# Overlapping the second half of the output projection with the first feed-forward matmuls, with new weight-slot assignments

A Trainium2 kernel in Tile, reviewed for correctness before it was run.

## The reference

~~~python
import jax, jax.numpy as jnp
from jax import lax
import numpy as np
D_MODEL = 1024
BATCH = 1
SEQ = 128
DEPTH = 1
DEC_BATCH = 1
DEC_SEQ = 512
PAST_LEN = 256
GRID_W = 64
D_MIX = D_MODEL
D_A = D_MIX // 2
D_B = D_MIX - D_A
H_A = 4
H_B = 4
DV_A = D_A // H_A
DK_A = DV_A // 2
DV_B = D_B // H_B
DK_B = DV_B // 2
R_ALPHA = 16
TAU_GLA = 16.0
CONV_K = 3
CHUNK = 64
D_FF = 4 * D_MODEL
EPS = 1e-6
SPLIT_SIZES = (H_A * DK_A, H_A * DK_A, D_A, D_A, 2 * R_ALPHA,
               H_B * DK_B, H_B * DK_B, D_B, D_B, 4 * H_B)
D_IN = sum(SPLIT_SIZES)
kernel_name = "hybrid_gla_mlstm_diffusion_step"
def rmsnorm(x, w):
    x32 = x.astype(jnp.float32)
    y = x32 * lax.rsqrt(jnp.mean(x32 * x32, axis=-1, keepdims=True) + EPS)
    return (y * w.astype(jnp.float32)).astype(x.dtype)
def head_rmsnorm(o, w):
    y = o * lax.rsqrt(jnp.mean(o * o, axis=-1, keepdims=True) + EPS)
    B, T, H, dv = o.shape
    return y.reshape(B, T, H * dv) * w.astype(jnp.float32)
def rev(a):
    return jnp.flip(a, axis=1)
def to_chunks(a):
    B, T, H = a.shape[:3]
    N = T // CHUNK
    if a.ndim == 4:
        return a.reshape(B, N, CHUNK, H, a.shape[-1]).transpose(1, 0, 3, 2, 4)
    return a.reshape(B, N, CHUNK, H).transpose(1, 0, 3, 2)
def from_chunks(o):
    N, B, H, L, d = o.shape
    return o.transpose(1, 0, 3, 2, 4).reshape(B, N * L, H, d)
def grid_dwconv(u, w, rows):
    B, T, C = u.shape
    img = u.reshape(B, rows, T // rows, C)
    out = lax.conv_general_dilated(img, w[:, :, None, :].astype(u.dtype), window_strides=(1, 1), padding='SAME',
                                   dimension_numbers=('NHWC', 'HWIO', 'NHWC'), feature_group_count=C)
    return out.reshape(B, T, C)
def gla_scan(q, k, v, g, S0):
    mask = jnp.tril(jnp.ones((CHUNK, CHUNK), dtype=bool))
    def step(S, inp):
        qc, kc, vc, gc = inp
        b = jnp.cumsum(gc, axis=2)
        diff = jnp.where(mask[:, :, None], b[:, :, :, None, :] - b[:, :, None, :, :], -jnp.inf)
        scores = jnp.einsum('bhtd,bhsd,bhtsd->bhts', qc, kc, jnp.exp(diff))
        o = jnp.einsum('bhts,bhsv->bhtv', scores, vc) + jnp.einsum('bhtd,bhdv->bhtv', qc * jnp.exp(b), S)
        bL = b[:, :, -1]
        S = jnp.exp(bL)[..., None] * S + jnp.einsum('bhsd,bhsv->bhdv', kc * jnp.exp(bL[:, :, None] - b), vc)
        return S, o
    S, o = lax.scan(step, S0.astype(jnp.float32), (to_chunks(q), to_chunks(k), to_chunks(v), to_chunks(g)))
    return from_chunks(o), S
def mlstm_scan(q, k, v, ig, lf, C0, n0, m0):
    mask = jnp.tril(jnp.ones((CHUNK, CHUNK), dtype=bool))
    def step(carry, inp):
        C, n, m = carry
        qc, kc, vc, ic, fc = inp
        F = jnp.cumsum(fc, axis=-1)
        D = jnp.where(mask, F[..., :, None] - F[..., None, :] + ic[..., None, :], -jnp.inf)
        inter = F + m[..., None]
        mt = jnp.maximum(inter, jnp.max(D, axis=-1))
        w_inter = jnp.exp(inter - mt)
        s = jnp.einsum('bhtd,bhsd->bhts', qc, kc) * jnp.exp(D - mt[..., None])
        num = jnp.einsum('bhts,bhsv->bhtv', s, vc) + w_inter[..., None] * jnp.einsum('bhtd,bhdv->bhtv', qc, C)
        den = jnp.sum(s, axis=-1) + w_inter * jnp.einsum('bhtd,bhd->bht', qc, n)
        h = num / jnp.maximum(jnp.abs(den), jnp.exp(-mt))[..., None]
        FL = F[..., -1]
        m_new = mt[..., -1]
        a = jnp.exp(FL + m - m_new)
        wk = jnp.exp(FL[..., None] - F + ic - m_new[..., None])
        C = a[..., None, None] * C + jnp.einsum('bhs,bhsd,bhsv->bhdv', wk, kc, vc)
        n = a[..., None] * n + jnp.einsum('bhs,bhsd->bhd', wk, kc)
        return (C, n, m_new), h
    f32 = jnp.float32
    (C, n, m), h = lax.scan(step, (C0.astype(f32), n0.astype(f32), m0.astype(f32)),
                            (to_chunks(q), to_chunks(k), to_chunks(v), to_chunks(ig), to_chunks(lf)))
    return from_chunks(h), C, n, m
def mixer(h, rows, S_gla, C_m, n_m, m_m, w_in, w_alpha2, b_alpha, b_mgate, conv_w, gnorm_a_w, gnorm_b_w, w_out):
    f32 = jnp.float32
    B, T, _ = h.shape
    z = h @ w_in
    qa, ka, va, ga, ra, qb, kb, vb, ob, gb = jnp.split(z, np.cumsum(SPLIT_SIZES)[:-1].tolist(), axis=-1)
    qa = qa.astype(f32).reshape(B, T, H_A, DK_A) * (DK_A ** -0.5)
    ka = ka.astype(f32).reshape(B, T, H_A, DK_A)
    va = va.astype(f32).reshape(B, T, H_A, DV_A)
    ra = ra.astype(f32).reshape(B, T, 2, R_ALPHA)
    loga = jax.nn.log_sigmoid(jnp.einsum('btzr,zrk->btzk', ra, w_alpha2.astype(f32)) + b_alpha.astype(f32)) / TAU_GLA
    loga = loga.reshape(B, T, 2, H_A, DK_A)
    oa_f, Sa_f = gla_scan(qa, ka, va, loga[:, :, 0], S_gla[:, 0])
    oa_b, Sa_b = gla_scan(rev(qa), rev(ka), rev(va), rev(loga[:, :, 1]), S_gla[:, 1])
    out_a = head_rmsnorm(oa_f + rev(oa_b), gnorm_a_w) * jax.nn.silu(ga.astype(f32))
    qk = jax.nn.silu(grid_dwconv(jnp.concatenate([qb, kb], axis=-1), conv_w, rows)).astype(f32)
    qb, kb = jnp.split(qk, 2, axis=-1)
    qb = qb.reshape(B, T, H_B, DK_B) * (DK_B ** -0.5)
    kb = kb.reshape(B, T, H_B, DK_B)
    vb = vb.astype(f32).reshape(B, T, H_B, DV_B)
    gates = gb.astype(f32).reshape(B, T, 4, H_B) + b_mgate.astype(f32)
    hb_f, C_f, n_f, m_f = mlstm_scan(qb, kb, vb, gates[:, :, 0], jax.nn.log_sigmoid(gates[:, :, 1]),
                                     C_m[:, 0], n_m[:, 0], m_m[:, 0])
    hb_b, C_b, n_b, m_b = mlstm_scan(rev(qb), rev(kb), rev(vb), rev(gates[:, :, 2]),
                                     rev(jax.nn.log_sigmoid(gates[:, :, 3])), C_m[:, 1], n_m[:, 1], m_m[:, 1])
    out_b = head_rmsnorm(hb_f + rev(hb_b), gnorm_b_w) * jax.nn.sigmoid(ob.astype(f32))
    out = jnp.concatenate([out_a, out_b], axis=-1).astype(h.dtype) @ w_out
    new_states = (jnp.stack([Sa_f, Sa_b], axis=1), jnp.stack([C_f, C_b], axis=1),
                  jnp.stack([n_f, n_b], axis=1), jnp.stack([m_f, m_b], axis=1))
    return out, new_states
def block(x, cond, rows, states, w_ada, b_ada, norm1_w, norm2_w, mix_params, w_ff1, w_ff2):
    mod = (jax.nn.silu(cond) @ w_ada + b_ada)[:, None, :]
    sh1, sc1, g1, sh2, sc2, g2 = jnp.split(mod.astype(x.dtype), 6, axis=-1)
    h = rmsnorm(x, norm1_w) * (1 + sc1) + sh1
    y, new_states = mixer(h, rows, *states, *mix_params)
    x = x + g1 * y
    h = rmsnorm(x, norm2_w) * (1 + sc2) + sh2
    x = x + g2 * (jnp.square(jax.nn.relu(h @ w_ff1)) @ w_ff2)
    return x, new_states
def setup_inputs(seed: int = 0) -> dict:
    key = jax.random.key(seed)
    ks = jax.random.split(key, 24)
    f32 = jnp.float32
    def nrm(k, shape, scale):
        return jax.random.normal(k, shape, f32) * scale
    gate_offset = jnp.array([0.0, 3.0, 0.0, 3.0], f32)[None, :, None]
    return {
        "x_prompt": nrm(ks[0], (BATCH, SEQ, D_MODEL), 1.0),
        "x_sample": nrm(ks[1], (DEC_BATCH, DEC_SEQ, D_MODEL), 1.0),
        "c": nrm(ks[2], (DEC_BATCH, D_MODEL), 1.0),
        "state_gla": nrm(ks[3], (DEC_BATCH, DEPTH, 2, H_A, DK_A, DV_A), 0.5),
        "state_mlstm_C": nrm(ks[4], (DEC_BATCH, DEPTH, 2, H_B, DK_B, DV_B), 0.5),
        "state_mlstm_n": jnp.abs(nrm(ks[5], (DEC_BATCH, DEPTH, 2, H_B, DK_B), 0.5)),
        "state_mlstm_m": nrm(ks[6], (DEC_BATCH, DEPTH, 2, H_B), 0.5),
        "c_ctx": nrm(ks[7], (D_MODEL,), 1.0),
        "w_ada": nrm(ks[8], (DEPTH, D_MODEL, 6 * D_MODEL), 0.5 * D_MODEL ** -0.5),
        "b_ada": nrm(ks[9], (DEPTH, 6 * D_MODEL), 0.02),
        "norm1_w": 1.0 + nrm(ks[10], (DEPTH, D_MODEL), 0.02),
        "norm2_w": 1.0 + nrm(ks[11], (DEPTH, D_MODEL), 0.02),
        "w_in": nrm(ks[12], (DEPTH, D_MODEL, D_IN), D_MODEL ** -0.5),
        "w_alpha2": nrm(ks[13], (DEPTH, 2, R_ALPHA, H_A * DK_A), R_ALPHA ** -0.5),
        "b_alpha": nrm(ks[14], (DEPTH, 2, H_A * DK_A), 0.1),
        "b_mgate": gate_offset + nrm(ks[15], (DEPTH, 4, H_B), 0.1),
        "conv_w": nrm(ks[16], (DEPTH, CONV_K, CONV_K, 2 * H_B * DK_B), 1.0 / CONV_K),
        "gnorm_a_w": 1.0 + nrm(ks[17], (DEPTH, D_A), 0.02),
        "gnorm_b_w": 1.0 + nrm(ks[18], (DEPTH, D_B), 0.02),
        "w_out": nrm(ks[19], (DEPTH, D_MIX, D_MODEL), D_MIX ** -0.5),
        "w_ff1": nrm(ks[20], (DEPTH, D_MODEL, D_FF), D_MODEL ** -0.5),
        "w_ff2": nrm(ks[21], (DEPTH, D_FF, D_MODEL), D_FF ** -0.5),
        "final_norm_w": 1.0 + nrm(ks[22], (D_MODEL,), 0.02),
    }
def reference(x_prompt, x_sample, c, state_gla, state_mlstm_C, state_mlstm_n, state_mlstm_m, c_ctx,
              w_ada, b_ada, norm1_w, norm2_w, w_in, w_alpha2, b_alpha, b_mgate, conv_w,
              gnorm_a_w, gnorm_b_w, w_out, w_ff1, w_ff2, final_norm_w):
    f32 = jnp.float32
    Bp = x_prompt.shape[0]
    rows_lat = x_sample.shape[1] // GRID_W
    zero_states = (jnp.zeros((Bp, 2, H_A, DK_A, DV_A), f32), jnp.zeros((Bp, 2, H_B, DK_B, DV_B), f32),
                   jnp.zeros((Bp, 2, H_B, DK_B), f32), jnp.zeros((Bp, 2, H_B), f32))
    xp = x_prompt
    xs = x_sample
    s_gla, s_C, s_n, s_m = [], [], [], []
    for l in range(DEPTH):
        mix_params = (w_in[l], w_alpha2[l], b_alpha[l], b_mgate[l], conv_w[l], gnorm_a_w[l], gnorm_b_w[l], w_out[l])
        xp, ctx_states = block(xp, c_ctx[None, :], 1, zero_states, w_ada[l], b_ada[l], norm1_w[l], norm2_w[l],
                               mix_params, w_ff1[l], w_ff2[l])
        s_gla.append(ctx_states[0]); s_C.append(ctx_states[1]); s_n.append(ctx_states[2]); s_m.append(ctx_states[3])
        cached = (state_gla[:, l], state_mlstm_C[:, l], state_mlstm_n[:, l], state_mlstm_m[:, l])
        xs, _ = block(xs, c, rows_lat, cached, w_ada[l], b_ada[l], norm1_w[l], norm2_w[l],
                      mix_params, w_ff1[l], w_ff2[l])
    y_prompt = rmsnorm(xp, final_norm_w)
    y_sample = rmsnorm(xs, final_norm_w)
    dt = x_prompt.dtype
    new_state_gla = jnp.stack(s_gla, axis=1).astype(dt)
    new_state_mlstm_C = jnp.stack(s_C, axis=1).astype(dt)
    new_state_mlstm_n = jnp.stack(s_n, axis=1).astype(dt)
    new_state_mlstm_m = jnp.stack(s_m, axis=1).astype(dt)
    return (y_prompt, y_sample, new_state_gla, new_state_mlstm_C, new_state_mlstm_n, new_state_mlstm_m)
_drawn_inputs = setup_inputs
def setup_inputs(seed=0):
    import zlib
    import numpy as np
    out = dict(_drawn_inputs(seed))
    spreads = {}
    factors = {'state_gla': 8.0,
     'state_mlstm_C': 8.0,
     'state_mlstm_n': 21.42,
     'state_mlstm_m': 8.0,
     'norm2_w': 6.131,
     'gnorm_a_w': 32.727,
     'gnorm_b_w': 40.258,
     'final_norm_w': 8.044}
    for name, (base, spread) in spreads.items():
        noise = np.random.default_rng([zlib.crc32(name.encode()), seed]).standard_normal(out[name].shape)
        drawn = base * np.exp(spread * noise) if base else spread * noise
        out[name] = __import__('jax').numpy.asarray(drawn.astype(out[name].dtype))
    for name, factor in factors.items():
        out[name] = (out[name] * factor).astype(out[name].dtype)
    return out
~~~

## The kernel before

This version passed the check below.

Parts that the change does not touch are left out, as marked.

~~~python
from contextlib import ExitStack
import numpy as np
import concourse.bacc as bacc
import concourse.bass as bass
import concourse.tile as tile
from concourse import mybir
from concourse._compat import with_exitstack
from concourse.bass_utils import run_bass_kernel_spmd
F32 = mybir.dt.float32
F32R = mybir.dt.float32r
BF16 = mybir.dt.bfloat16
U8 = mybir.dt.uint8
AF = mybir.ActivationFunctionType
ALU = mybir.AluOpType
PSUM = bass.MemoryType.PSUM
P = 128
D = 1024
NT = 5
T = NT * P
KT = D // P
EPS = 1e-6
SPANS = ((0, 384), (384, 640))
CONDS = ((0, 0, P), (1, P, T))
GW = 64
AHEAD = 2
ROWS = 8
NEG = -1.0e30
MAIN_SET = "natural_log_exp_and_others"
CB_COND, CB_N1, CB_N2, CB_BAL, CB_CONV, CB_GN, CB_BIG, CB_BFG, CB_M0, CB_BA, CB_FN, CB_SC, CB_SEL, CB_W = 0, 256, 264, 272, 276, 312, 320, 321, 322, 323, 371, 379, 381, 383
KB_ID, KB_LM, KB_W = 0, 128, 320
def const_blob():
    k = np.zeros((P, KB_W), np.float32)
    k[:, KB_ID:KB_ID + P] = np.eye(P)
    s32 = (np.arange(P) % 32)[:, None]
    t32 = np.arange(32)[None, :]
    for i, m in enumerate((1, 2, 4, 8, 16)):
        k[:, KB_LM + 32 * i:KB_LM + 32 * (i + 1)] = (s32 // (2 * m) == t32 // (2 * m)) & (s32 // m != t32 // m)
    k[:, KB_LM + 160:KB_LM + 192] = s32 == t32
    return k
@with_exitstack
def hybrid_step(ctx: ExitStack, tc: tile.TileContext, I, O):
# ... lines 42 to 47 left out
    dramp = ctx.enter_context(tc.tile_pool(name="dramp", bufs=1, space=bass.MemoryType.DRAM))
    const = ctx.enter_context(tc.tile_pool(name="const", bufs=1))
    hp = ctx.enter_context(tc.tile_pool(name="hp", bufs=1))
    stp = ctx.enter_context(tc.tile_pool(name="stp", bufs=2))
    whp = ctx.enter_context(tc.tile_pool(name="whp", bufs=3))
    wlp = ctx.enter_context(tc.tile_pool(name="wlp", bufs=3))
    sm = ctx.enter_context(tc.tile_pool(name="sm", bufs=4))
    pmx = ExitStack()
    pxx = ExitStack()
    pools = {"pm": pmx.enter_context(tc.tile_pool(name="pm", bufs=3, space=PSUM)),
             "px": pxx.enter_context(tc.tile_pool(name="pxs", bufs=3, space=PSUM, reuse_waits="tile"))}
    def bank(name):
        return pools["pm"].tile([P, 512], F32, tag="mm", name=name)
    def xbank(name):
        return pools["px"].tile([P, 512], F32, tag=pools.get("tag", "mx"), name=name)
    order = mybir.DependencyInfo(mybir.DependencyClass.NoSync, mybir.DependencyReason.DATA)
    tables = {"set": None, "users": []}
    def behind(late, early):
        tc.add_manual_dep(late, early.name, order, reason="issue order")
    def act(out, in_, func, **kw):
        ins = nc.scalar.activation(out, in_, func, **kw)
        if func in (AF.Exp, AF.Ln, AF.Silu, AF.Sigmoid):
            behind(ins.ins, tables["set"])
            tables["users"].append(ins.ins)
        return ins
    def act_set(name):
# ... lines 74 to 80 left out
    cb = const.tile([P, CB_W], F32, name="cb")
    kb = const.tile([P, KB_W], F32, name="kb")
    ident = kb[:, KB_ID:KB_ID + P]
    def split_l(dst, src, hi, eng=None):
        return (eng or dve).tensor_tensor(out=dst, in0=src, in1=hi.bitcast(F32), op=ALU.subtract)
    def slot(hp_, lp_):
        return lambda: (hp_.tile([P, 1024], F32R, tag="wh", name="wh"), lp_.tile([P, 1024], F32R, tag="wl", name="wl"))
    def pair_slot(pool, tag):
        def make():
            w = pool.tile([P, 2, 1024], F32R, tag=tag, name="w" + tag)
            return w[:, 0, :], w[:, 1, :]
        return make
    main = slot(whp, wlp)
    wpools = [main]
    gcol = [cb[:, CB_GN + k:CB_GN + k + 1] for k in range(KT)]
    todo = [(I["win0"][1][kk], None) for kk in range(2)]
    todo += [(I["win"][0, hf][kk], None) for hf in range(2) for kk in range(2)]
    todo += [(I["winc"][fh][kk], None) for fh in range(2) for kk in range(2)]
    todo += [(I["win"][blk, hf][kk], None) for blk in (1, 2, 3) for hf in range(2) for kk in range(2)]
    todo += [(I["wout"][n, t], gcol[2 * t:2 * t + 2]) for n in range(2) for t in range(4)]
    for f in range(32):
        todo.append((I["wff1"][f], None))
        if f % 4 == 0 and f > 0:
            todo += [(I["wff2"][f - 4 + i], None) for i in range(4)]
    todo += [(I["wff2"][28 + i], None) for i in range(4)]
    ready = []
    def fetch():
        src, scale = todo.pop(0)
        st = stp.tile([P, 1024], F32, tag="st", name="st")
        load(st, src)
        wh, wl = wpools[0]()
        if len(wpools) > 1:
            wpools.pop(0)
        if scale is None:
            act(wh, st, AF.Copy)
            split_l(wl, st, wh)
        else:
            n = 1024 // len(scale)
            for i, g in enumerate(scale):
                s = slice(n * i, n * (i + 1))
                act(wh[:, s], st[:, s], AF.Copy, scale=g)
                stt(out=wl[:, s], in0=st[:, s], scalar=g, in1=wh[:, s].bitcast(F32),
                    op0=ALU.mult, op1=ALU.subtract)
        ready.append((wh, wl))
    def weights():
        with tc.high_priority():
            while todo and len(ready) <= AHEAD:
                fetch()
        return ready.pop(0)
    def three(out, ah, al, bh, bl, start, stop):
        mm(out, lhsT=ah, rhs=bh, start=start, stop=False)
        mm(out, lhsT=ah, rhs=bl, start=False, stop=False)
        mm(out, lhsT=al, rhs=bh, start=False, stop=stop)
    def rstd(ss, n, width, name):
        v = sm.tile([P, width], F32, tag="rs_v%d" % width, name=name + "_v")
        ts(out=v, in0=ss, scalar1=1.0 / n, scalar2=EPS, op0=ALU.mult, op1=ALU.add)
        r = sm.tile([P, width], F32, tag="rs_r%d" % width, name=name + "_r")
        act(r, v, AF.Ln)
        act(r, r, AF.Exp, scale=-0.5)
        t = sm.tile([P, width], F32, tag="rs_t%d" % width, name=name + "_t")
# ... lines 141 to 144 left out
    def sum_mm(ps, parts, lo, hi, start=True, stop=True):
        for i, a in enumerate(parts):
            mm(ps[:, 0:hi - lo], lhsT=ones, rhs=a[:, lo:hi], start=start and i == 0, stop=stop and i == len(parts) - 1)
    def rstd_all(ps, r, v, t, lo, hi):
        n = hi - lo
# ... lines 150 to 156 left out
    eps = const.tile([P, 1], F32, name="eps")
    nc.gpsimd.memset(eps, EPS)
    ones = const.tile([P, P], F32, name="ones")
    nc.gpsimd.memset(ones, 1.0)
    twos = const.tile([P, 32], F32, name="twos")
    nc.gpsimd.memset(twos, 2.0)
    wz = const.tile([P, 512], BF16, name="wz")
    nc.gpsimd.memset(wz, 0.0)
    hH = hp.tile([P, KT, T], F32R, name="hH")
    hL = hp.tile([P, KT, T], F32R, name="hL")
    AB = const.tile([P, 6, KT, 2], F32, name="AB")
    SH1, SC1, G1, SH2, SC2, G2 = range(6)
    sc = const.tile([P, KT, 32], F32, name="sc")
    su = ExitStack()
    sup = su.enter_context(tc.tile_pool(name="sup", bufs=1, reuse_waits="tile"))
    wx = sup.tile([P, KT, 48], F32, name="wx")
    xT = sup.tile([P, KT, T], F32, name="xT")
# ... lines 174 to 179 left out
    wal0 = sup.tile([96, 512], F32, name="wal0")
    wal = const.tile([96, 512], F32R, name="wal")
# ... lines 182 to 184 left out
    b1c = const.tile([P, 2, KT], F32, name="b1c")
    for i, g in enumerate((SC1, SC2)):
        ts(out=b1c[:, i, :], in0=cb[:, CB_BA + 8 * g:CB_BA + 8 * g + 8], scalar1=1.0, scalar2=None, op0=ALU.add)
    jks = []
    for k in range(KT):
        jk = sup.tile([P, T], F32, tag="jk", bufs=4, name="jk")
        act(jk, xT[:, k, :], AF.Square)
        jks.append(jk)
        if k % 2 == 1:
            tt(out=jk, in0=jks[k - 1], in1=jk, op=ALU.add)
    r1 = sup.tile([P, T], F32, name="r1")
    v1 = sup.tile([P, T], F32, name="v1")
    sqt = sup.tile([P, T], F32, name="sqt")
    def modulate(src, k):
        tmp = sup.tile([P, T], F32, tag="mt", bufs=2, name="mt")
# ... lines 200 to 230 left out
    def feat_banks(name):
        a, b, c_ = bank(name + "a"), bank(name + "b"), bank(name + "c")
        return ((a[:, 0:384], c_[:, 0:256]), (b[:, 0:384], c_[:, 256:512]))
    def feat_flags(k, f, hf):
        return k == 0 and (hf == 0 or f == 0), k == KT - 1 and (hf == 0 or f == 1)
    wxs = sup.tile([P, KT, 112], F32R, name="wxs")
    nc.gpsimd.memset(wxs.bitcast(F32), 0.0)
    b0 = feat_banks("b0")
    bx = [pools["px"].tile([P, 512], F32, tag="bx%d" % i, bufs=1, name="bx%d" % i) for i in range(2)]
    w0 = []
    def ada_first(k):
        sts = []
        for r in range(2):
            st = sup.tile([P, 1024], F32, tag="sta", bufs=8, name="sta")
            load(st, I["ada0"][k, r])
            sts.append(st)
        if k == 0:
            load(wx, I["winx"])
        if k == 2:
            load(kb, I["consts"])
        if k % 2 == 0:
            q = k // 2
            st0 = sup.tile([P, 512], F32, tag="st0", bufs=2, name="st0")
            s = slice(512 * (q % 2), 512 * (q % 2) + 512)
            load(st0, I["win0"][0, q // 2, :, s])
            if q % 2 == 0:
                w0.append((whp.tile([P, 1024], F32R, tag="wh", name="wh0"),
                           wlp.tile([P, 1024], F32R, tag="wl", name="wl0")))
# ... lines 259 to 264 left out
    def ada_first_cols(k, pa):
        ada_cols(pa, ((SH1, k, 1), (SC1, k, 1)), sup.tile([P, 256], F32, tag="mr", bufs=2, name="mr"))
    def first_mm(k):
        wh0, wl0 = w0[k // 4]
        for i, (w, h) in enumerate(((wh0, hH), (wl0, hH), (wh0, hL))):
            for f in range(2):
                o = (k % 4) * 256 + f * P
                for hf, (lo, hi) in enumerate(SPANS):
                    first, last = feat_flags(k, f, hf)
                    mm(b0[f][hf], lhsT=w[:, o:o + P], rhs=h[:, k, lo:hi], start=first and i == 0, stop=last and i == 2)
# ... lines 275 to 277 left out
    def extra_mm(k):
        for hf, (lo, hi) in enumerate(SPANS):
            for hl in (0, 1) if k == 0 else (1, 0):
                m = 48 if hl else 112
                mm(bx[hf][0:m, 0:hi - lo], lhsT=wxs[:, k, 0:m], rhs=(hH, hL)[hl][:, k, lo:hi],
                   start=k == 0 and not hl, stop=k == KT - 1 and not hl)
    with tc.manual_schedule(engines={mybir.EngineType.PE}):
        keep_warm(16)
        sps = [xbank("ssq%d" % i) for i in range(2)]
        for k in range(1, KT, 2):
            for hf, (lo, hi) in enumerate(SPANS):
                sum_mm(sps[hf], (jks[k],), lo, hi, k == 1, k == KT - 1)
        for hf, (lo, hi) in enumerate(SPANS):
            rstd_all(sps[hf], r1, v1, sqt, lo, hi)
        pas = {}
# ... lines 293 to 315 left out
    def evac_qk(pair, p, both=False):
        for f in range(2):
            for hf, (lo, hi) in enumerate(SPANS):
                o, w = zqk[:, p, 1 - f, lo:hi], 0.125 if f == 0 else 1.0
                if both and hf == 1:
                    ts(out=o, in0=pair[f][hf], scalar1=w, scalar2=None, op0=ALU.mult)
                else:
                    act(o, pair[f][hf], AF.Copy, scale=w)
    with tc.high_priority():
        fetch()
        fetch()
    su.close()
    mix = ctx.enter_context(ExitStack())
    keep_st = ctx.enter_context(ExitStack())
    keep = keep_st.enter_context(tc.tile_pool(name="keep", bufs=1, side="right", reuse_waits="tile"))
    big = mix.enter_context(tc.tile_pool(name="big", bufs=1, reuse_waits="tile"))
    t2p = mix.enter_context(tc.tile_pool(name="t2p", bufs=8, reuse_waits="tile"))
    def t2(name, n=512, dt=F32):
        return t2p.tile([P, n], dt, tag="t2", name=name)
    zqk = keep.tile([P, 2, 2, T], F32, tag="P1", name="zqk")
    igT = big.tile([P, T], F32, tag="igT", name="igT")
    lfT = big.tile([P, T], F32, tag="lfT", name="lfT")
    for t_ in (igT, lfT):
        nc.gpsimd.memset(t_, 0.0)
    gr = big.tile([48, T], F32, tag="gr", name="gr")
    ras = big.tile([96, T], F32R, tag="E", bufs=3, name="ras")
    for hf, (lo, hi) in enumerate(SPANS):
        n = hi - lo
        act(gr[:, lo:hi], bx[hf][64:112, 0:n], AF.Copy)
# ... lines 345 to 348 left out
    evac_qk(b0, 0, True)
    pxx.close()
    pxx = ctx.enter_context(ExitStack())
    pools["px"] = pxx.enter_context(tc.tile_pool(name="px", bufs=4, space=PSUM, reuse_waits="tile"))
    pools["ada"] = pxx.enter_context(tc.tile_pool(name="pada", bufs=1, space=PSUM, reuse_waits="tile"))
# ... lines 354 to 356 left out
    g1m = keep.tile([P, 2, 512], F32, name="g1m")
    def ada_steps():
        for b in (2, 3, 0, 1):
            pa = pools["ada"].tile([P, 512], F32, tag="ada", name="ada2")
            for rnd in range(2):
                with tc.high_priority():
                    sts = []
                    for kk in range(2):
                        st = stp.tile([P, 1024], F32, tag="sta", name="sta2")
                        load(st, I["ada"][b, 2 * rnd + kk])
                        sts.append(st)
                    ada_mm(pa, rnd, sts)
                if rnd == 0:
# ... lines 370 to 379 left out
    def proj_feat(name, evac, mixin=False, part=h_part):
        acc = feat_banks(name)
        for kk in range(2):
            wh, wl = weights()
            for f in range(2):
                for hf, (lo, hi) in enumerate(SPANS):
                    for k4 in range(4):
                        k = 4 * kk + k4
                        o = k4 * 256 + f * P
                        bh, bl = part(k, lo, hi)
                        three(acc[f][hf], wh[:, o:o + P], wl[:, o:o + P], bh, bl, *feat_flags(k, f, hf))
            if mixin:
                next(ada_it, None)
        with tc.high_priority():
            evac(acc)
    def proj_half(name, evac, mixin=False):
        acc = [bank(name + "%d" % i) for i in range(3)]
        for kk in range(2):
            wh, wl = weights()
            for c in range(NT):
                o = acc[c // 2][:, 256 * (c % 2):256 * (c % 2) + 256]
                for k4 in range(4):
                    k = 4 * kk + k4
# ... lines 403 to 405 left out
            if mixin:
                next(ada_it, None)
        with tc.high_priority():
            for i in range(3):
                n = 2 if i < 2 else 1
                evac(2 * i, n, acc[i][:, 0:256 * n].rearrange("p (c v) -> p c v", v=256))
    def proj_tok(dst, mixin=False, halves=(0, 1)):
        for hf in halves:
            proj_half("pt",
                      lambda c, n, a: act(dst[:, c:c + n, 256 * hf:256 * hf + 256], a, AF.Copy), mixin)
    rm = big.tile([P, T], F32, tag="rm", name="rm")
    nc.gpsimd.memset(rm, 1.0)
    nc.gpsimd.memset(rm.rearrange("p (c t) -> p c t", t=P)[:, :, 0:1], 0.0)
    lmask = const.tile([P, 6, 32], U8, name="lmask")
    dve.tensor_copy(lmask, kb[:, KB_LM:KB_LM + 192].rearrange("p (i t) -> p i t", t=32))
    bg = keep.tile([P, 2, 2, T], F32, tag="P3", name="bg")
    SA = big.tile([P, NT, 4, P], F32, tag="P4", name="SA")
    va = keep.tile([P, NT, 512], F32, tag="P2", name="va")
    def etile(name, dt=F32):
        return big.tile([P, 2, T], dt, tag="E", bufs=3, name=name)
    def chunks(ap):
        return ap.rearrange("p (c t) -> p c t", t=P)
    ebl = const.tile([P, 4, NT], F32, name="ebl")
    half = (slice(0, 64), slice(64, P))
    for p in range(2):
# ... lines 431 to 441 left out
        tt(out=bg[:, p], in0=bg[:, p], in1=ua, op=ALU.subtract)
    proj_feat("b1", lambda acc: evac_qk(acc, 1), True)
    sds = []
    for p in range(2):
# ... lines 446 to 458 left out
        sd = t2("sd")[:, 0:320].rearrange("p (h c t) -> p h c t", h=2, t=32)
        for i, (w, x) in enumerate(((ones, x1), (twos, e1[:, 1, :]))):
            for h2 in range(2):
                ps = xbank("sd1")
# ... lines 463 to 470 left out
                else:
                    dve.copy_predicated(sd[:, h2], lmask[:, 5:6, :].to_broadcast([P, NT, 32]), v)
        sds.append(sd)
    def diag_scores(Kx, Qx, name):
        out = []
        for h2 in range(2):
            ps = xbank(name)
            r = slice(64 * h2, 64 * h2 + 64)
            for c in range(NT):
                for b in range(4):
                    s = slice(c * P + 32 * b, c * P + 32 * b + 32)
                    mm(ps[32 * b:32 * b + 32, c * 32:c * 32 + 32], lhsT=Kx[r, s], rhs=Qx[r, s],
                       start=True, stop=True)
            out.append(ps[:, 0:160].rearrange("p (c t) -> p c t", t=32))
        return out
    def merge(p, i, ps):
# ... lines 487 to 531 left out
    for p in range(2):
        for i, m in enumerate((2, 4, 8, 16)):
            e = level(p, m)
            merge(p, i + 1, diag_scores(e[:, 0, :], e[:, 1, :], "sd%d" % m))
    for p in range(2):
        for b in range(4):
            r = slice(32 * b, 32 * b + 32)
            act(SA[r, :, 2 * p:2 * p + 2, r].rearrange("p c h t -> p h c t"), sds[p][r], AF.Copy)
    with tc.high_priority():
        for p in range(2):
            level32(p)
# ... lines 543 to 545 left out
    for p in range(2):
        e = etile("ktil")
        for z in range(2):
            bz = chunks(bg[:, p, z, :])
            last = bz[:, :, P - 1:P] if z == 0 else bz[:, :, 0:1]
            tt(out=chunks(e[:, z, :]), in0=last.to_broadcast([P, NT, P]), in1=bz, op=ALU.subtract)
            for h2, r in enumerate(half):
                act(ebl[half[z], 2 * p + h2, :].unsqueeze(2), last[r], AF.Exp, scale=1.0 / 16.0)
        act(e, e, AF.Exp, scale=1.0 / 16.0)
        tt(out=e, in0=e, in1=zqk[:, p, 0:1, :].to_broadcast([P, 2, T]), op=ALU.mult)
        ktil.append(e)
        eb = etile("eb")[:, :, P:T]
        act(eb, bg[:, p, :, P:T], AF.Exp, scale=1.0 / 16.0)
        for z in range(2):
            for h2, r in enumerate(half):
                tt(out=bg[half[z], p, h2, P:T], in0=eb[r, z], in1=zqk[r, p, 1, P:T], op=ALU.mult)
    proj_tok(va, True)
    def stile(name):
        return big.tile([P, 4, 129], F32, tag="S", bufs=4, name=name)
    def step_chunks(j):
        return (0, 0) if j < 0 else (1 + j, 4 - j)
    S = [None] + [stile("S%d" % c) for c in range(1, NT)]
    for z, c in enumerate((1, NT - 1)):
        nc.scalar.dma_start(out=S[c][half[z], :, 0:P], in_=I["sgla"][half[z]])
    def gla_update(j):
# ... lines 571 to 586 left out
        if j < 0:
# ... lines 588 to 590 left out
            return
        for z, (new, old) in enumerate(((j + 2, j + 1), (3 - j, 4 - j))):
            for h in range(4):
                stt(out=S[new][half[z], h, 0:P], in0=S[old][half[z], h, 0:P], scalar=ebl[half[z], h, cs[z]:cs[z] + 1],
# ... lines 595 to 597 left out
    def head_norm(views, ss_name):
        ss = sm.tile([P, 4], F32, tag="hss", name=ss_name)
# ... lines 600 to 619 left out
    gdr = dramp.tile([2, 2, 4, T], F32, name="gdr")
    R = slice(0, 36)
    er = etile("er")
    lx = er[:, 0, :]
    FT = er[:, 1, :]
# ... lines 625 to 627 left out
    nc.gpsimd.memset(er2, 0.0)
    ts(out=igT[R], in0=igT[R], scalar1=cb[R, CB_BIG:CB_BIG + 1], scalar2=None, op0=ALU.add)
    act(lx[R], lfT[R], AF.Abs, bias=cb[R, CB_BFG:CB_BFG + 1])
    act(lx[R], lx[R], AF.Exp, scale=-1.0)
# ... lines 632 to 648 left out
    mp = const.tile([P, NT], F32, name="mp")
# ... lines 650 to 661 left out
    t4 = er2[:, 1, :]
    ts(out=t4[0:36], in0=mT[R], scalar1=-1.0, scalar2=None, op0=ALU.mult)
    for z in range(2):
        r = slice(32 * z, 32 * z + 4)
# ... lines 666 to 673 left out
    for z in range(2):
        for p in range(2):
            wr = t2("wr")
            for h2 in range(2):
                h = 2 * p + h2
                nc.gpsimd.dma_start(out=wr[64 * h2:64 * h2 + 64, :], in_=gdr[1, z, h:h + 1, P:T].to_broadcast([64, 512]))
            wreps.append(wr)
    cin = big.tile([P, 4, T], F32, tag="P5", name="cin")
    cout = big.tile([P, 4, T], F32, tag="P4", name="cout")
    for fh in range(2):
        def evac_c(acc):
            for f in range(2):
                for hf, (lo, hi) in enumerate(SPANS):
                    act(cin[:, 2 * fh + f, lo:hi], acc[f][hf], AF.Copy)
        proj_feat("cf", evac_c, True)
    for f in range(4):
# ... lines 690 to 709 left out
    act_set(MAIN_SET)
    ts(out=cout[:, 0:2, :], in0=cout[:, 0:2, :], scalar1=0.125, scalar2=None, op0=ALU.mult)
    vb = keep.tile([P, NT, 4, 129], F32, tag="P6", name="vb")
    nc.gpsimd.memset(vb[:, :, :, P:P + 1], 1.0)
# ... lines 714 to 721 left out
    ew = const.tile([P, NT, 100], F32, name="ew")
# ... lines 723 to 726 left out
    acol = const.tile([P, NT, 36], F32, name="acol")
    act(acol, pta[:, 0:180].rearrange("p (c w) -> p c w", w=36), AF.Copy)
    qw = big.tile([P, 2, 2, 512], F32, tag="P5", name="qw")
    abl = const.tile([P, 2, 2, 4], F32, name="abl")
# ... lines 731 to 736 left out
    C = [stile("C0")]
    nc.scalar.dma_start(out=C[0], in_=I["smls"])
    def mls_update(j):
# ... lines 740 to 768 left out
        else:
            C.append(dst)
    for j in range(-1, 3):
        mls_update(j)
    for _ in ada_it:
        pass
    zga = keep.tile([P, NT, 512], F32, tag="P1", name="zga")
    pxx.close()
    pxx = ExitStack()
    psc = pxx.enter_context(tc.tile_pool(name="psc", bufs=2, space=PSUM, reuse_waits="tile"))
    pno = pxx.enter_context(tc.tile_pool(name="pno", bufs=3, space=PSUM, reuse_waits="tile"))
    zob = keep.tile([P, NT, 512], F32, tag="P3", name="zob")
    def mls_scores(c):
        tk = slice(c * P, (c + 1) * P)
        sbs = []
        for z in range(2):
# ... lines 785 to 792 left out
            for i in range(4):
                h = 2 * (i % 2) + i // 2
                act(sv[:, i, :], sv[:, i, :], AF.Exp, bias=acol[:, c, 32 * z + h:32 * z + h + 1])
            sbs.append(sb)
        pq = [psc.tile([P, 512], F32, tag="sc", name="pq") for h2 in range(2)]
        for p in range(2):
# ... lines 799 to 806 left out
    def mls_out(c, sbs):
        nb = etile("nb").rearrange("p z t -> p (z t)")[:, 0:1032].rearrange("p (z h v) -> p z h v", z=2, v=129)
        rows = [slice(0, 64), slice(64, P)]
        for z in range(2):
            pn = [pno.tile([P, 512], F32, tag="pn", name="pn") for h2 in range(2)]
            for p in range(2):
# ... lines 813 to 816 left out
                if c > 0:
                    j = c - 1 if z == 0 else 4 - c
                    for h2, r in enumerate(rows):
                        mm(o[h2], lhsT=qw[r, z, p, (c - 1) * P:c * P], rhs=C[j][r, 2 * z + p, :], start=False, stop=True)
            for h2 in range(2):
                act(nb[:, z, h2::2, :], pn[h2][:, 0:258].rearrange("p (h v) -> p h v", v=129), AF.Copy)
        den = sm.tile([P, 2, 4], F32, tag="den", name="den")
# ... lines 824 to 832 left out
    for c in range(NT):
        if c + 2 < NT:
            sq.append(mls_scores(c + 2))
        hs = mls_out(c, sq.pop(0))
        r = head_norm([hs[:, h * P:(h + 1) * P] for h in range(4)], "rb")
        for h in range(4):
            s = slice(h * P, (h + 1) * P)
            ts(out=vb[:, c, h, 0:P], in0=hs[:, s], scalar1=r[:, h:h + 1], scalar2=None, op0=ALU.mult)
    proj_tok(zga, halves=(0, 1))
    def ob_half(hf):
        s = slice(256 * hf, 256 * hf + 256)
        proj_half("ob", lambda c, n, a: act(zob[:, c:c + n, s], a, AF.Sigmoid if hf else AF.Copy))
    ob_half(0)
    pxx.close()
    pmx.close()
    pools["px"] = pools["pm"] = ctx.enter_context(tc.tile_pool(name="pf", bufs=8, space=PSUM, reuse_waits="tile"))
    pools["tag"] = "mm"
    mix.close()
    ffp = ctx.enter_context(tc.tile_pool(name="ffp", bufs=1, reuse_waits="tile"))
    xr = ffp.tile([P, NT, D], F32, name="xr")
    for c in range(NT):
        nc.scalar.dma_start(out=xr[:, c, :], in_=I["xtok"][c])
    opst = ctx.enter_context(ExitStack())
    opp = opst.enter_context(tc.tile_pool(name="opp", bufs=1, reuse_waits="tile"))
    va4 = va.rearrange("p c (h v) -> p c h v", v=P)
    zga4 = zga.rearrange("p c (h v) -> p c h v", v=P)
    zob4 = zob.rearrange("p c (h v) -> p c h v", v=P)
    outs = [tuple(opp.tile([P, 4, T], F32R, name="oa" + n) for n in "HL")]
# ... lines 861 to 870 left out
    def cond_rows(pool, tag):
        t_ = pool.tile([P, 2560], F32, tag=tag, name="cr")
        return t_[:, 0:2048].rearrange("p (n k) -> p n k", k=D), t_[:, 2048:2560].bitcast(BF16)
    def silu_rows(cr):
        nc.scalar.dma_start(out=cr, in_=I["crep"].unsqueeze(0).to_broadcast([P, 2, D]))
        for n in range(2):
            sg = stp.tile([P, 1024], F32, tag="sta", name="sg")
            act(sg, cr[:, n, :], AF.Sigmoid)
            nc.gpsimd.tensor_tensor(out=cr[:, n, :], in0=cr[:, n, :], in1=sg, op=ALU.mult)
    def ada_dot(g, ft, after=None):
        st = stp.tile([P, 1024], F32, tag="sta", name="stg")
        nc.gpsimd.dma_start(out=st, in_=I["adag"][0 if g == SH2 else 1, ft])
        for n in range(2):
            a = AB[:, g, ft, n:n + 1]
            i = stt(out=junk, in0=st, scalar=1.0, in1=cr[:, n, :], op0=ALU.mult, op1=ALU.mult, accum_out=a)
            if after is not None:
                behind(i.ins, after)
            tt(out=a, in0=a, in1=cb[:, CB_BA + 8 * g + ft:CB_BA + 8 * g + ft + 1], op=ALU.add)
# ... lines 889 to 893 left out
    outs.append(tuple(keep.tile([P, 4, T], F32R, tag=t, name="ob" + t) for t in ("P2", "P1")))
    for hf in range(2):
        s = slice(256 * hf, 256 * hf + 256)
        if hf:
            ob_half(hf)
        for c in range(NT):
            if hf == 0:
                act(zob[:, c, s], zob[:, c, s], AF.Sigmoid)
            gate_out(vb, zob4, outs[1], c, 2 * hf, 2)
    cr, junk = cond_rows(opp, "cr")
    silu_rows(cr)
    act_set(MAIN_SET)
    crd = dramp.tile([2, D], F32, name="crd")
    nc.gpsimd.dma_start(out=crd.unsqueeze(0), in_=cr[0:1])
    def wide(name):
        return ffp.tile([P, 512], F32, tag="wg", bufs=2, name=name)
    sel = wide("sel")[:, 0:2 * P].rearrange("p (n m) -> p n m", m=P)
    for n in range(2):
        act(sel[:, n, :], ones, AF.Copy, scale=cb[:, CB_SEL + n:CB_SEL + n + 1])
    g1r = opp.tile([P, 2, D], F32, name="g1r")
    for b in range(2):
        for n in range(2):
            pt = bank("g1")
            mm(pt, lhsT=sel[:, n, :], rhs=g1m[:, b, :], start=True, stop=True)
            act(g1r[:, n, 512 * b:512 * b + 512], pt, AF.Copy)
    for k in range(KT):
        ada_dot(SH2, k)
    def cond(c):
        return 0 if c == 0 else 1
    extra = pair_slot(opp, "wx")
    wpools[:] = [main] * (3 - len(ready)) + [extra, pair_slot(keep, "P3"), pair_slot(keep, "P6"), main, extra, main, main]
    def wout_mm(acc, w, c, t):
        for i in range(2):
            k = 2 * t + i
            oh, ol = (o[:, k % 4, c * P:(c + 1) * P] for o in outs[k // 4])
            s = slice(512 * i, 512 * i + 512)
            three(acc, oh, ol, w[0][:, s], w[1][:, s], k == 0, k == KT - 1)
    def wout_add(acc, c, s):
        with tc.high_priority():
            t_ = wide("wg")
            tt(out=t_, in0=acc, in1=g1r[:, cond(c), s], op=ALU.mult)
            tt(out=xr[:, c, s], in0=t_, in1=xr[:, c, s], op=ALU.add)
    def square_sum(c, name):
        ss = sm.tile([P, 3], F32, tag="ss3", name=name)
        for n in range(2):
            s = slice(512 * n, 512 * n + 512)
            act(ffp.tile([P, 512], BF16, tag="jk", name="jk"), xr[:, c, s], AF.Square, accum_out=ss[:, n:n + 1])
        tt(out=ss[:, 2:3], in0=ss[:, 0:1], in1=ss[:, 1:2], op=ALU.add)
        return rstd(ss[:, 2:3], D, 1, name)
    acc = [bank("wo%d" % c) for c in range(NT)]
    for t in range(4):
        w = weights()
        for c in range(NT):
            wout_mm(acc[c], w, c, t)
    for c in range(NT):
        wout_add(acc[c], c, slice(0, 512))
    xh = opp.tile([P, 5, 512], F32, tag="cr", name="xh")
    def normed(c):
        r = square_sum(c, "r2")
        for q in range(2):
            xn = xh[:, q, :]
            ts(out=xn, in0=xr[:, c, 512 * q:512 * q + 512], scalar1=r[:, 0:1], scalar2=None, op0=ALU.mult)
            pt = bank("hT")
            for i in range(4):
                nc.tensor.transpose(pt[:, i * P:(i + 1) * P], xn[:, i * P:(i + 1) * P], ident)
            u = xh[:, 2 + (2 * c + q) % 3, :]
            for i in range(4):
                k = 4 * q + i
                sl = slice(i * P, (i + 1) * P)
                a, b = AB[:, SC2, k, cond(c):cond(c) + 1], AB[:, SH2, k, cond(c):cond(c) + 1]
                if i % 2:
                    act(u[:, sl], pt[:, sl], AF.Identity, bias=b, scale=a)
                else:
                    ts(out=u[:, sl], in0=pt[:, sl], scalar1=a, scalar2=b, op0=ALU.mult, op1=ALU.add)
            uv = u.rearrange("p (k t) -> p k t", t=P)
            hv, lv = (h[:, 4 * q:4 * q + 4, c * P:(c + 1) * P] for h in (hH, hL))
            act(hv, uv, AF.Copy)
            split_l(lv, uv, hv)
    w = [weights() for t in range(4)]
    for c in range(NT):
        acc = bank("wo%d" % c)
        for t in range(4):
            wout_mm(acc, w[t], c, t)
        wout_add(acc, c, slice(512, D))
        if c > 0:
            with tc.high_priority():
                normed(c - 1)
    with tc.high_priority():
        normed(NT - 1)
    opst.close()
    keep_st.close()
    ff = ctx.enter_context(tc.tile_pool(name="ff", bufs=1, reuse_waits="tile"))
    whp2 = ctx.enter_context(tc.tile_pool(name="whp2", bufs=2, reuse_waits="tile"))
    wlp2 = ctx.enter_context(tc.tile_pool(name="wlp2", bufs=2, reuse_waits="tile"))
    more = slot(whp2, wlp2)
    wpools[:] = [main] * (3 - len(ready)) + [more, more] + [main, main, main, more, more] * 12 + [main]
    FSP = ((0, 256), (256, T))
    def ff1_mm(w, lo, hi):
        wh, wl = w
        ps = bank("ff1")
        for k in range(KT):
            three(ps[:, 0:hi - lo], wh[:, k * P:(k + 1) * P], wl[:, k * P:(k + 1) * P],
                  hH[:, k, lo:hi], hL[:, k, lo:hi], k == 0, k == KT - 1)
        return ps
    def ff1(f, w, early=None):
        gh = ff.tile([P, T], F32R, tag="gh", bufs=6, name="gh")
        gl = ff.tile([P, T], F32R, tag="gl", bufs=6, name="gl")
        u = ff.tile([P, T], F32, tag="u", bufs=2, name="u")
        for i, (lo, hi) in enumerate(FSP if early is None else ((0, 256), (256, 512), (512, T))):
            ps = ff1_mm(w, lo, hi) if early is None else early[i]
            act(u[:, lo:hi], ps[:, 0:hi - lo], AF.Relu)
        act(u, u, AF.Square)
        act(gh, u, AF.Copy)
        splits.append(split_l(gl, u, gh).ins)
        return gh, gl
    cr, junk = cond_rows(ff, "rows")
    nc.scalar.dma_start(out=cr, in_=crd.unsqueeze(0).to_broadcast([P, 2, D]))
    y = ff.tile([P, NT, D], F32, name="y")
    def ff2(g, gs, evac):
        w = [weights() for i in range(4)]
        def part(ps, c, n, ks):
            s = slice(512 * n, 512 * n + 512)
            for k in ks:
                three(ps, gs[k][0][:, c * P:(c + 1) * P], gs[k][1][:, c * P:(c + 1) * P],
                      w[k][0][:, s], w[k][1][:, s], k == 0, k == 3)
        for c in range(NT):
            pss = [bank("ff2") for n in range(2)]
            for ks in ((range(3), (3,)) if g == 7 and c == 0 else (range(4),)):
                for n in range(2):
                    part(pss[n], c, n, ks)
                    if 3 in ks:
                        evac(c, n, slice(512 * n, 512 * n + 512), pss[n])
    def acc_y(g):
        def ev(c, n, s, ps):
            if g == 0:
                act(y[:, c, s], ps, AF.Copy)
            else:
                tt(out=y[:, c, s], in0=ps, in1=y[:, c, s], op=ALU.add)
            if g == 6:
                tt(out=y[:, c, s], in0=y[:, c, s], in1=rows[:, cond(c), s], op=ALU.mult)
                tt(out=xr[:, c, s], in0=y[:, c, s], in1=xr[:, c, s], op=ALU.add)
        return ev
    def g2_rows():
        rows = ff.tile([P, 3, 1024], F32, tag="rows", name="g2r")
        nc.scalar.dma_start(out=rows[:, 2, :], in_=I["fnw"].to_broadcast([P, D]))
        for n in range(2):
            for q in range(2):
                pt = bank("g2")
                for i in range(4):
                    gb = ff.tile([P, P], F32, tag="gb", bufs=4, name="gb")
                    ts(out=gb, in0=ones, scalar1=AB[:, G2, 4 * q + i, n:n + 1], scalar2=None, op0=ALU.mult)
                    mm(pt[:, i * P:(i + 1) * P], lhsT=gb, rhs=ident, start=True, stop=True)
                act(rows[:, n, 512 * q:512 * q + 512], pt, AF.Copy)
        return rows
    splits = []
    ws = [weights() for f in range(2)]
    early = [[ff1_mm(w, *s) for w in ws] for s in ((0, 256), (256, 512), (512, T))]
    gs = []
    for f in range(32):
        gs.append(ff1(f, ws[f], [e[f] for e in early]) if f < 2 else ff1(f, weights()))
        if 5 <= f < 13:
            ada_dot(G2, f - 5, splits[f])
        if f == 17:
            rows = g2_rows()
        if f % 4 == 0 and f > 0:
            ff2(f // 4 - 1, gs[0:4], acc_y(f // 4 - 1))
            del gs[0:4]
    def last(c, n, s, ps):
        t_ = wide("yg")
        tt(out=t_, in0=ps, in1=rows[:, cond(c), s], op=ALU.mult)
        tt(out=xr[:, c, s], in0=t_, in1=xr[:, c, s], op=ALU.add)
        if n == 0:
            return
        r = square_sum(c, "r3")
        for i in range(2):
            h = slice(512 * i, 512 * i + 512)
            stt(out=xr[:, c, h], in0=xr[:, c, h], scalar=r[:, 0:1], in1=rows[:, 2, h], op0=ALU.mult, op1=ALU.mult)
            (nc.scalar if i else nc.sync).dma_start(out=O["out_y"][c, :, h], in_=xr[:, c, h])
    ff2(7, gs, last)
def lay_out(x_prompt, x_sample, c, state_gla, state_mlstm_C, state_mlstm_n, state_mlstm_m, c_ctx, w_ada, b_ada,
            norm1_w, norm2_w, w_in, w_alpha2, b_alpha, b_mgate, conv_w, gnorm_a_w, gnorm_b_w, w_out, w_ff1, w_ff2,
            final_norm_w):
    f = np.float32
    def col(v):
        return np.asarray(v, f).reshape(-1, P).T
    a = {}
# ... lines 1080 to 1129 left out
    a["walpha"] = np.tile(wal.reshape(32, 512), (3, 1))
# ... lines 1131 to 1134 left out
    a["smls"] = np.ascontiguousarray(np.concatenate([sC, sn], axis=3).transpose(2, 0, 1, 3)).reshape(P, 4, 129)
    wo = np.asarray(w_out, f).reshape(4, 2, P, 2, 512)
    a["wout"] = np.ascontiguousarray(wo.transpose(3, 0, 2, 1, 4)).reshape(2, 4, P, 1024)
    w1 = np.asarray(w_ff1, f).reshape(KT, P, 32, P)
    a["wff1"] = np.ascontiguousarray(w1.transpose(2, 1, 0, 3)).reshape(32, P, 1024)
    a["wff2"] = np.asarray(w_ff2, f).reshape(32, P, 1024)
    return a
OUTS = {"out_y": (NT, P, D), "out_2": (P, 512), "out_3": (P, 4, 129), "out_5": (2, 4)}
def kernel(**inputs):
    arrays = lay_out(**inputs)
    nc = bacc.Bacc("TRN2", target_bir_lowering=False, num_devices=1)
    I = {n: nc.dram_tensor("in_%s_dram" % n, v.shape, mybir.dt.from_np(v.dtype), kind="ExternalInput").ap()
         for n, v in arrays.items()}
    O = {n: nc.dram_tensor("%s_dram" % n, s, F32, kind="ExternalOutput").ap() for n, s in OUTS.items()}
    with tile.TileContext(nc, schedule_with_timeline_sim=True) as tc:
        hybrid_step(tc, I, O)
    r = run_bass_kernel_spmd(nc, [{"in_%s_dram" % n: v for n, v in arrays.items()}], core_ids=[0])
# ... lines 1152 to 1160 left out
~~~

## The change

The change starts the first two feed-forward weight blocks before every token chunk has been normalised. The second half of the output projection, `normed` and the `early` matmuls are interleaved by token range, so the tensor engine has work while normalisation runs. The list of weight slots is rearranged so that `ff1` block 1 takes the pair slot in `opp`, and the later list is adjusted to match. The arithmetic is meant to stay the same.

~~~diff
--- before.py
+++ after.py
@@ -920,9 +920,9 @@
         ada_dot(SH2, k)
     def cond(c):
         return 0 if c == 0 else 1
     extra = pair_slot(opp, "wx")
-    wpools[:] = [main] * (3 - len(ready)) + [extra, pair_slot(keep, "P3"), pair_slot(keep, "P6"), main, extra, main, main]
+    wpools[:] = [main] * (3 - len(ready)) + [extra, pair_slot(keep, "P3"), pair_slot(keep, "P6"), main, main, main, extra]
     def wout_mm(acc, w, c, t):
         for i in range(2):
             k = 2 * t + i
             oh, ol = (o[:, k % 4, c * P:(c + 1) * P] for o in outs[k // 4])
@@ -968,39 +968,52 @@
             uv = u.rearrange("p (k t) -> p k t", t=P)
             hv, lv = (h[:, 4 * q:4 * q + 4, c * P:(c + 1) * P] for h in (hH, hL))
             act(hv, uv, AF.Copy)
             split_l(lv, uv, hv)
-    w = [weights() for t in range(4)]
-    for c in range(NT):
-        acc = bank("wo%d" % c)
-        for t in range(4):
-            wout_mm(acc, w[t], c, t)
-        wout_add(acc, c, slice(512, D))
-        if c > 0:
-            with tc.high_priority():
-                normed(c - 1)
-    with tc.high_priority():
-        normed(NT - 1)
-    opst.close()
-    keep_st.close()
-    ff = ctx.enter_context(tc.tile_pool(name="ff", bufs=1, reuse_waits="tile"))
-    whp2 = ctx.enter_context(tc.tile_pool(name="whp2", bufs=2, reuse_waits="tile"))
-    wlp2 = ctx.enter_context(tc.tile_pool(name="wlp2", bufs=2, reuse_waits="tile"))
-    more = slot(whp2, wlp2)
-    wpools[:] = [main] * (3 - len(ready)) + [more, more] + [main, main, main, more, more] * 12 + [main]
     FSP = ((0, 256), (256, T))
+    EARLY = ((0, 256), (256, 512), (512, T))
     def ff1_mm(w, lo, hi):
         wh, wl = w
         ps = bank("ff1")
         for k in range(KT):
             three(ps[:, 0:hi - lo], wh[:, k * P:(k + 1) * P], wl[:, k * P:(k + 1) * P],
                   hH[:, k, lo:hi], hL[:, k, lo:hi], k == 0, k == KT - 1)
         return ps
+    w = [weights() for t in range(4)]
+    ws, early = [], []
+    def wout_second(c):
+        acc = bank("wo%d" % c)
+        for t in range(4):
+            wout_mm(acc, w[t], c, t)
+        wout_add(acc, c, slice(512, D))
+    with tc.high_priority():
+        for c in range(3):
+            wout_second(c)
+        normed(0)
+        wout_second(3)
+        normed(1)
+    ws = [weights() for f in range(2)]
+    early.append([ff1_mm(v, *EARLY[0]) for v in ws])
+    with tc.high_priority():
+        wout_second(4)
+        normed(2)
+        normed(3)
+    early.append([ff1_mm(v, *EARLY[1]) for v in ws])
+    with tc.high_priority():
+        normed(4)
+    early.append([ff1_mm(v, *EARLY[2]) for v in ws])
+    opst.close()
+    keep_st.close()
+    ff = ctx.enter_context(tc.tile_pool(name="ff", bufs=1, reuse_waits="tile"))
+    whp2 = ctx.enter_context(tc.tile_pool(name="whp2", bufs=2, reuse_waits="tile"))
+    wlp2 = ctx.enter_context(tc.tile_pool(name="wlp2", bufs=2, reuse_waits="tile"))
+    more = slot(whp2, wlp2)
+    wpools[:] = [main] * (4 - len(ready)) + [more, more] + [main, main, main, more, more] * 12 + [main]
     def ff1(f, w, early=None):
         gh = ff.tile([P, T], F32R, tag="gh", bufs=6, name="gh")
         gl = ff.tile([P, T], F32R, tag="gl", bufs=6, name="gl")
         u = ff.tile([P, T], F32, tag="u", bufs=2, name="u")
-        for i, (lo, hi) in enumerate(FSP if early is None else ((0, 256), (256, 512), (512, T))):
+        for i, (lo, hi) in enumerate(FSP if early is None else EARLY):
             ps = ff1_mm(w, lo, hi) if early is None else early[i]
             act(u[:, lo:hi], ps[:, 0:hi - lo], AF.Relu)
         act(u, u, AF.Square)
         act(gh, u, AF.Copy)
@@ -1045,10 +1058,8 @@
                     mm(pt[:, i * P:(i + 1) * P], lhsT=gb, rhs=ident, start=True, stop=True)
                 act(rows[:, n, 512 * q:512 * q + 512], pt, AF.Copy)
         return rows
     splits = []
-    ws = [weights() for f in range(2)]
-    early = [[ff1_mm(w, *s) for w in ws] for s in ((0, 256), (256, 512), (512, T))]
     gs = []
     for f in range(32):
         gs.append(ff1(f, ws[f], [e[f] for e in early]) if f < 2 else ff1(f, weights()))
         if 5 <= f < 13:
~~~

## The check

The check is the build for the chip, then a run in the instruction-level simulator with its race detector on. The run must end, and the outputs must be finite and agree with the reference within bounds. The ways it can end:

A. it passes
B. a data race: two accesses to the same memory (SBUF, PSUM or DRAM) that nothing orders, a PSUM bank conflict among them
C. a semaphore race: a wait that different increments can meet, or an increment or clear that is not ordered with a wait and can change what the wait sees
D. deadlock or hang: instructions wait on each other for ever, whether the build finds the cycle, the simulator stops, or the run times out
E. NaN or inf turns up in an output or on the way
F. wrong values: finite, but they differ from the reference by more than the check allows
G. a read of memory that was never written or still holds another tile's data, or an access out of bounds
H. the build refuses the kernel: no space, an operand or instruction that the hardware rules do not allow, or a check of the builder such as low-precision accumulation
I. the chip stops the program with an error

## The review, before the run

**Weight slots: least trust.** `weights()` fetches until `ready` holds three entries, then pops one. So `ready` holds two entries, wout0 and wout1, when the first `wpools[:] =` runs. The new list is main, extra, P3, P6, main, main, main, extra.

- First-half calls: wout2 goes to main, wout3 to extra, wout4 to P3, wout5 to P6.
- `w = [weights() for t in range(4)]`: wout6 to main, wout7 to main, ff1_0 to main, ff1_1 to extra.
- The list now holds only `extra`, and `if len(wpools) > 1` keeps the last entry for good.
- `ws = [weights() for f in range(2)]` has moved ahead of the new list. Its two calls pop ff1_0 and ff1_1, but they also fetch ff1_2 and ff1_3, both into `extra`.

`extra` is tag `wx` of `opp`, a pool with `bufs=1`. ff1_2 must wait until ff1_1 has been read by the last `early` group, which can happen. ff1_3 must wait until ff1_2 has been read, and that read is in `ff1(2, weights())`, traced after `opst.close()`. Both tiles therefore outlive their pool, and `ff` is opened over its space.

The old list ended in `main`, and the two `ws` calls made their fetches after the replacement list, so no `opp` weight survived the close. The new `[main] * (4 - len(ready))` only affects ff1_4 onward and does not repair this.

**Can the schedule drain?** The PSUM pool `pf` has 8 banks. The three `early` rounds hold 2 × 3 = 6, and `ff1(2)` takes the other 2. `ff1(3)` needs a bank freed by a Relu that writes `u`, a tile in `ff`.

If `ff` cannot have its space until `opp` is drained, then `opp` waits for ff1_3's readers, these wait for a bank, the bank waits for `u`, and `u` waits for `opp`. That is a cycle.

With `reuse_waits="tile"` the wait may be narrower. `u` probably lies above `wx`, and then the kernel could get through slowly. The builder may instead reject a tile used after its pool closes. If it releases tiles at the close, ff1_3 or an `ff` tile could overwrite ff1_2 before it is read.

**Other weight slots.** wout6, wout7 and ff1_0 reuse main slots of wout0, wout1 and wout2, all read in the first half. ff1_1 reuses wout3's slot, also read there. P3 and P6 are used as before.

**Staging.** `st` has two buffers, so ff1_2 and ff1_3 can hold both while they wait for `wx`. This delays ff1_4 but adds no cycle of its own before `ff` opens.

**PSUM before the close.** `early[0]` holds 2 banks while wout4 and `normed(2)` and `normed(3)` rotate through 6. `early[1]` raises this to 4, leaving 4 for `normed(4)`. The last group raises it to 6. Each `ff1` accumulation has its own bank, so no `start` clears another group's bits.

**Ordering of `hH` and `hL`.** `EARLY[0]` covers tokens 0–255, written by `normed(0)` and `normed(1)`. `EARLY[1]` covers chunks 2 and 3, and `EARLY[2]` covers chunk 4. Each `normed(c)` is traced after both column halves of `xr[:, c]` are complete and before its readers. These are ordinary tile dependencies.

**Indices and numerics.** `early` is still range-major, so `[e[f] for e in early]` matches `EARLY` in `ff1`. Widths are at most 256 columns for early groups and 384 for `FSP`, within one bank. The three-product split and its order are unchanged. `ff1_mm` is defined before use.

**Uninitialised data.** `AB` for SC2 and SH2 is filled before `normed`, as before. No new tile lacks a writer.

A 0.14, B 0.05, C 0.01, D 0.45, E 0.01, F 0.05, G 0.12, H 0.16, I 0.01

Forecast: D

## The result

The version deadlocked.

~~~text
DeadlockException: Deadlock detected!
Tile stg_5274 (needed by I-5275, InstDMACopy from kernel.py::882) is waiting for a slot of tag 'sta' of pool 'stp' (bufs=2); all of that tag's slots are held by stg_5134, stg_5204.
Tile ff1_4787 (needed by I-4788, InstMatmult from kernel.py::131) is waiting for a slot of tag 'mm' of pool 'pf' (bufs=8); all of that tag's slots are held by ff1_4387, ff1_4412, ff1_4543, ff1_4568, ff1_4632, ff1_4657, ff1_4723, ff1_4749.
Tile wh_4920 (needed by I-4922, InstActivation from kernel.py::68) is waiting for a slot of tag 'wh' (without tag= or offset=, a tile's tag is its name) of pool 'whp' (bufs=3); all of that tag's slots are held by wh_4716, wh_4780, wh_4914.
Tile st_5070 (needed by I-5071, InstDMACopy from kernel.py::79) is waiting for a slot of tag 'st' (without tag= or offset=, a tile's tag is its name) of pool 'stp' (bufs=2); all of that tag's slots are held by st_4918, st_4924.
If the tiles on a line above must be live at the same time, raise bufs= for their tag or give some of them another tag.
  line 1160, in kernel: with tile.TileContext(nc, schedule_with_timeline_sim=True) as tc:
~~~

## The repair

A later version passed the same check. Against the failing version:

~~~diff
--- before.py
+++ after.py
@@ -915,19 +915,19 @@
         for n in range(2):
             pt = bank("g1")
             mm(pt, lhsT=sel[:, n, :], rhs=g1m[:, b, :], start=True, stop=True)
             act(g1r[:, n, 512 * b:512 * b + 512], pt, AF.Copy)
     for k in range(KT):
         ada_dot(SH2, k)
     def cond(c):
         return 0 if c == 0 else 1
     extra = pair_slot(opp, "wx")
-    wpools[:] = [main] * (3 - len(ready)) + [extra, pair_slot(keep, "P3"), pair_slot(keep, "P6"), main, main, main, extra]
+    wpools[:] = [main] * (3 - len(ready)) + [extra, pair_slot(keep, "P3"), pair_slot(keep, "P6"), main, main, main, extra, main, main]
     def wout_mm(acc, w, c, t):
         for i in range(2):
             k = 2 * t + i
             oh, ol = (o[:, k % 4, c * P:(c + 1) * P] for o in outs[k // 4])
             s = slice(512 * i, 512 * i + 512)
             three(acc, oh, ol, w[0][:, s], w[1][:, s], k == 0, k == KT - 1)
     def wout_add(acc, c, s):
         with tc.high_priority():
             t_ = wide("wg")
@@ -1001,19 +1001,19 @@
     with tc.high_priority():
         normed(4)
     early.append([ff1_mm(v, *EARLY[2]) for v in ws])
     opst.close()
     keep_st.close()
     ff = ctx.enter_context(tc.tile_pool(name="ff", bufs=1, reuse_waits="tile"))
     whp2 = ctx.enter_context(tc.tile_pool(name="whp2", bufs=2, reuse_waits="tile"))
     wlp2 = ctx.enter_context(tc.tile_pool(name="wlp2", bufs=2, reuse_waits="tile"))
     more = slot(whp2, wlp2)
-    wpools[:] = [main] * (4 - len(ready)) + [more, more] + [main, main, main, more, more] * 12 + [main]
+    wpools[:] = [more, more] + [main, main, main, more, more] * 12 + [main]
     def ff1(f, w, early=None):
         gh = ff.tile([P, T], F32R, tag="gh", bufs=6, name="gh")
         gl = ff.tile([P, T], F32R, tag="gl", bufs=6, name="gl")
         u = ff.tile([P, T], F32, tag="u", bufs=2, name="u")
         for i, (lo, hi) in enumerate(FSP if early is None else EARLY):
             ps = ff1_mm(w, lo, hi) if early is None else early[i]
             act(u[:, lo:hi], ps[:, 0:hi - lo], AF.Relu)
         act(u, u, AF.Square)
         act(gh, u, AF.Copy)
~~~

## Which parts matter

Each of these was run through the same check:

- only the part of the repair at lines 924 to 924 (from `wpools[:] = [main] * (3 - len(ready)) + [extra, pair_slot(keep, "P3"),`) of the failing version: passed the check
- only the part of the repair at lines 1010 to 1010 (from `wpools[:] = [main] * (4 - len(ready)) + [more, more] + [main, main, ma`) of the failing version: deadlocked, as before

## Why

**The fault.** The first list ends in `extra`, and `ws = [weights() for f in range(2)]` now runs before the second `wpools[:] =`.

- `ready` holds two entries (wout0 and wout1) when the first list is set, so the list has eight slots: main, extra, P3, P6, main, main, main, extra.
- The first four `weights()` calls fetch wout2 to wout5. The four for `w` fetch wout6, wout7, ff1_0 and ff1_1.
- ff1_1 takes the last `extra`, and `if len(wpools) > 1` leaves that entry in place.
- The two `ws` calls then fetch ff1_2 and ff1_3, both into `extra`: tag `wx` of `opp`, one buffer.

Their readers are `ff1(2, ...)` and `ff1(3, ...)`, written after `opst.close()` and after `ff` is opened. Before the change, the two `ws` calls made their fetches (ff1_2 and ff1_3) from the second list, which has no `opp` slot.

**How it locks, in code order.**

1. The three `early` rounds write six banks: ff1_4387, ff1_4412, ff1_4543, ff1_4568, ff1_4632 and ff1_4657. They are freed by the Relus of trips f = 0 and 1, which write `u` in `ff`.
2. Trip f = 2 takes the last two banks, ff1_4723 and ff1_4749, so ff1_2 had been loaded into `wx`.
3. Trip f = 3 needs ff1_4787 and finds all eight `mm` slots held.

The ids fit the trips. A group is one tile and 24 matmuls, a Relu makes 26, and a fetch takes six ids.

By then ff1_3 was in `wx`. The `st` slots are held by st_4918 and st_4924, and tiles of a tag are first written in code order, so every earlier `st` tile, ff1_3's included, had been read and released. ff1_3 stays in `wx` until trip 3's matmuls run.

ff1_4387 is still held, so trip 0's first Relu had not freed it. That Relu comes before trip 3 in the code. The reading that fits is that it lacks space in `ff` until ff1_3 leaves `opp`. ff1_3 waits for trip 3, trip 3 waits for a bank, and the bank waits for that Relu.

**The other printed lines follow.**

- wh_4716, wh_4780 and wh_4914 are ff1_4, wff2[0] and wff2[3], all read from trip 4 on. So wh_4920 (ff1_5) cannot enter `whp`.
- st_5070 is trip 5's fetch and waits behind the two held `st` tiles.
- stg_5134 and stg_5204 belong to `ada_dot` in trips 5 and 6, whose `stt` operations are placed behind `splits[f]`. stg_5274 is trip 7's.

**The repair.** Appending `main, main` at line 924 sends ff1_2 and ff1_3 to `whp` and `wlp`, which stay open. Only ff1_1 remains in the last `extra`, and its readers, the `early` groups, all precede `opst.close()`. That part alone passed. It removes the cycle and does not merely silence the check.

Line 1010, dropping `[main] * (4 - len(ready))`, deadlocked as before on its own. It moves ff1_4 and wff2[0] into the `more` slots and has no part in the cure. Its effect on timing is not shown.

**Not settled.** No printed line names the wait for space in `ff`, and the byte layout of `opp` and `ff` is not shown. Which `ff` tile overlaps `wx` is therefore inferred. Whether ff1_2 alone in `extra` would also lock is not run. More PSUM banks are no option: `pf` already has all eight.

## On a chip

No program reaches the chip: the exception is raised at `with tile.TileContext(nc, schedule_with_timeline_sim=True) as tc:`, while the kernel is being built. The message reports slot waits that the scheduler could not satisfy. That they close into a cycle through `ff` is inferred from the code, as said above.

## The review in hindsight

The forecast was right, and for the cause that the run of parts confirms. The deciding step was counting the list against the calls: "The list now holds only `extra`, and `if len(wpools) > 1` keeps the last entry for good", joined to the observation that `ws` had moved ahead of the new list. The bank count of six and two, with trip 3 left waiting, matches the held tiles in the message. The remark that `[main] * (4 - len(ready))` "does not repair this" holds for the failing version, which has that term, and the run of line 1010 alone shows that dropping it does not help either.

One hedge had no support: "`u` probably lies above `wx`, and then the kernel could get through slowly". No layout was worked out for it. The message shows ff1_4387 still held, so trip 0's first Relu had not freed its bank.

## What to carry to other kernels

When a prefetching call moves across the point where its slot list is replaced, recount which entry each fetch pops, including the fetches that run ahead and the rule for the last entry. Then check, for every tile taken from a pool that closes soon, that its last reader is written before the close. If a reader comes later, look for a resource, such as the eight PSUM banks here, that this reader and the first users of the next pool both need.
